# A change to a kernel

A Trainium2 kernel in raw Bass. Each change is traced through the code before it is run; then its result is given, and at the end why.

## The inputs

From the reference program:

~~~python
D_MODEL = 1024
BATCH = 1
SEQ = 1024
DEPTH = 1
MIX_DIM = D_MODEL
RWKV_HEADS = 8
RWKV_HEAD_DIM = 64
RWKV_DIM = RWKV_HEADS * RWKV_HEAD_DIM
LORA_W = 64
LORA_A = 64
LORA_G = 128
DIFF_HEADS = 4
DIFF_HEAD_DIM = 64
DIFF_DIM = DIFF_HEADS * 2 * DIFF_HEAD_DIM
RWKV_COLS = 3 * RWKV_DIM + LORA_W + LORA_A + LORA_G
DIFF_COLS = 3 * DIFF_DIM
IN_COLS = RWKV_COLS + DIFF_COLS
Q_BLOCK = 128
D_FF = 2816
CONV_WIDTH = 3
DECAY_SCALE = math.exp(-0.5)
RWKV_LN_EPS = 64e-5
NORM_EPS = 1e-6
SUBLN_EPS = 1e-5
NEG_INF = -1e30
CHUNK = 64
HEAD_DIM = 64
H_FOX = 8
H_CHK = 8
W_FOX = H_FOX * HEAD_DIM
W_CHK = H_CHK * HEAD_DIM
LEFT_CHUNKS = 8
MAX_REL = 128
N_REL = 2 * MAX_REL + 1
N_BRANCH = 2
D_FF_2 = 4 * D_MODEL
EPS = 1e-6
NEG = -1e30
N_IN = 3 * W_FOX + H_FOX + 3 * W_CHK + N_BRANCH * D_MODEL
SPLITS = tuple(np.cumsum([W_FOX, W_FOX, W_FOX, H_FOX, W_CHK, W_CHK, W_CHK]).tolist())
_drawn_inputs = setup_inputs
def setup_inputs(seed=0):
    out = dict(first_inputs(seed))
    for name, value in second_inputs(seed + 1).items():
        if name != "x":
            out[name + "_2"] = value
    return out
def setup_inputs(seed=0):
    import zlib
    import numpy as np
    out = dict(_drawn_inputs(seed))
    spreads = {}
    factors = {'k_k': 8.0,
     'ln_x_b': 5.452,
     'lambda_q1': 8.0,
     'conv_b': 3.24,
     'norm1_2': 8.0,
     'rel_bias_2': 3.632,
     'norm2_2': 4.076,
     'final_norm_2': 2.673}
    for name, (base, spread) in spreads.items():
        noise = np.random.default_rng([zlib.crc32(name.encode()), seed]).standard_normal(out[name].shape)
        drawn = base * np.exp(spread * noise) if base else spread * noise
        out[name] = __import__('jax').numpy.asarray(drawn.astype(out[name].dtype))
    for name, factor in factors.items():
        out[name] = (out[name] * factor).astype(out[name].dtype)
    return out
~~~

## The kernel

This version passes the check below. Parts that the changes do not touch are left out, as marked.

~~~python
import math
from contextlib import ExitStack
import numpy as np
import concourse.bass as bass
from concourse import mybir
F32 = mybir.dt.float32
F32R = mybir.dt.float32r
ALU = mybir.AluOpType
ACT = mybir.ActivationFunctionType
AX_X = mybir.AxisListType.X
P = 128
T = 1024
D = 1024
KT = D // P
TT = T // P
HALF = 512
RWKV_TILES = 4
# ... lines 18 to 21 left out
FF_TILES = D_FF // P
# ... lines 23 to 36 left out
N_REL = 2 * P + 1
REL = BAND + P - 1
VECTORS = [
# ... lines 40 to 46 stand in the diff
for _name, _tiles in VECTORS:
# ... lines 48 to 55 left out
U_BRANCH = U_QKV2 + 40
U_OUT2 = U_BRANCH + KT
U_UP2 = U_OUT2 + KT
U_END = U_UP2 + FF2_TILES
DOWN1 = FF_TILES // 2
DOWN2 = FF2_TILES // 2
CHUNK = 64
class Steps:
    def __init__(self, sem, names):
        self.sem, self.names, self.at = sem, names, 0
# ... lines 66 to 69 left out
    def done(self, instruction, name):
        assert self.names[self.at % len(self.names)] == name, (name, self.names[self.at % len(self.names)])
        self.at += 1
        instruction.then_inc(self.sem, 1)
    def wait(self, eng, name, j):
        eng.wait_ge(self.sem, j * len(self.names) + (len(self.names) + self.index[name] + 1))
# ... lines 76 to 80 left out
def build_program(nc, a, out):
    ctx = ExitStack()
    with ctx:
        base = 16512
        KB = 1024
        def at(name, offset_kb, shape, dt=F32):
            return nc.alloc_sbuf_tensor_at(name, shape, dt, offset=base + int(offset_kb * KB))
        def sem(name):
            return ctx.enter_context(nc.semaphore(name))
        def dram(name, shape):
            return nc.dram_tensor(name, shape, F32, kind="Internal").ap()
        xh = at("xh", 0, [P, KT, T], F32R)
        xl = at("xl", 32, [P, KT, T], F32R)
        wh = at("wh", 64, [P, 2, KT, P], F32R)
        wl = at("wl", 72, [P, 2, KT, P], F32R)
        wraw = at("wraw", 80, [P, 2, KT, P])
        cols = at("cols", 204, [P, NCOLS])
        ident = at("ident", 205.25, [P, P])
        ones = at("ones", 205.75, [P, P])
        headones = at("headones", 206.25, [P, P])
        small = at("small", 206.75, [P, 64])
        rstd = at("rstd", 144, [P, T])
        src = at("src", 184, [P, 2, T])
        sq = at("sq", 192, [P, 2, T])
        ss = at("ss", 200, [P, T])
# ... lines 106 to 108 left out
        stage = at("stage", 153, [P, 2, T])
# ... lines 110 to 116 left out
        dh = at("dh", 88, [P, 2, D], F32R)
        dl = at("dl", 96, [P, 2, D], F32R)
        fh = at("fh", 148, [P, 2, 2, T], F32R)
        fl = at("fl", 164, [P, 2, 2, T], F32R)
# ... lines 121 to 125 left out
        gates = at("gates", 128, [P, 2, 2, T])
# ... lines 127 to 134 stand in the diff
        residual = dram("residual", (KT, P, T))
        proj1 = dram("proj1", (IN_TILES, P, T))
# ... lines 137 to 143 stand in the diff
        gl = at("gl", 92, [P, T])
# ... lines 145 to 191 left out
        bias = at("bias", 136, [P, 2, T])
# ... lines 193 to 196 left out
        ot = at("ot", 188, [P, T])
        hs = at("hs", 120, [P, 2, T], F32R)
        ls = at("ls", 128, [P, 2, T], F32R)
        qs2 = at("qs2", 88, [P, 2, T], F32R)
        kh2 = at("kh2", 96, [P, 2, T], F32R)
        kl2 = at("kl2", 104, [P, T], F32R)
# ... lines 203 to 209 stand in the diff
        tri_r = at("tri_r", 201.5, [P, P], F32R)
        ident_r = at("ident_r", 202, [P, P], F32R)
# ... lines 212 to 228 left out
        x_sq = sem("x_sq")
        x_lo = sem("x_lo")
        ss_done = sem("ss_done")
        stat_sum = sem("stat_sum")
        stat_root = sem("stat_root")
        rstd_ready = sem("rstd_ready")
        w_loaded = [sem(f"w_loaded{s}") for s in range(2)]
        w_hi = sem("w_hi")
        w_lo = sem("w_lo")
        mm_done = sem("mm_done")
        evac_done = sem("evac_done")
        shift_done = sem("shift_done")
        stage_ready = sem("stage_ready")
        stage_stored = [sem(f"stage_stored{s}") for s in range(2)]
        phase = sem("phase")
        marks = sem("marks")
        def col(name, i, n=1):
            return cols[:, COL[name] + i:COL[name] + i + n]
        def col_at(name, i):
            return cols[:, bass.ds(COL[name] + i, 1)]
        def w_cols(w, col0, rows=D):
            return w[0:rows, bass.ds(col0, P)].rearrange("(k p) c -> p k c", p=P)
        def load_w(sp, n, s, source, first=False):
            if not first:
                sp.wait_ge(w_lo, n - 1)
            sp.dma_start(wraw[:, s, :, :], source).then_inc(w_loaded[s], 16)
        def split_hi(act, n, s, first=False):
# ... lines 256 to 259 left out
        def split_lo(pool, n, s, first=False):
            pool.wait_ge(w_hi, n + 1)
            nc.gpsimd.tensor_tensor(wl[:, s, :, :], wraw[:, s, :, :], wh[:, s, :, :].bitcast(F32),
                                    ALU.subtract).then_inc(w_lo, 1)
        def unit_products(pe, n, s, ready=None, first=False, x=None, before=None):
            hi, lo = x or (xh, xl)
            pe.wait_ge(w_lo, n + 1)
            if not first:
                pe.wait_ge(evac_done, n - 1)
            for kt in range(KT):
                if before is not None:
                    before(kt)
                if ready is not None:
                    pe.wait_ge(x_lo, ready + kt + 1)
                mm = three_products(2 * s, wh[:, s, kt, :], wl[:, s, kt, :], hi[:, kt, :], lo[:, kt, :],
                                    kt == 0, kt == KT - 1)
            mm.then_inc(mm_done, 1)
        def three_products(bank, w_hi_, w_lo_, x_hi_, x_lo_, start, stop):
            for w, x, k in ((w_hi_, x_hi_, 0), (w_hi_, x_lo_, 1), (w_lo_, x_hi_, 2)):
                for h in range(2):
                    mm = nc.tensor.matmul(ps[:, bank + h, :], w, x[:, h * HALF:(h + 1) * HALF],
                                          start=start and k == 0, stop=stop and k == 2)
            return mm
# ... lines 283 to 308 left out
        def prep_dve(dve, r, q, gain, sums=False):
# ... lines 310 to 342 left out
        NBLK = TT
        SQUARINGS = 5
        ROWS = [slice(0, CHUNK), slice(CHUNK, P)]
# ... lines 346 to 373 left out
        def prepare_pe(pe, j, what, first=False):
# ... lines 375 to 399 left out
        def scores_pe(pe, j, first=False):
# ... lines 401 to 828 left out
            out_dve.done(nc.vector.tensor_reduce(y_mean[:, :, :], yb[:, :, :, :], AX_X, ALU.add), "sum")
# ... lines 830 to 935 left out
                self.pool = Steps(sem(f"{kind}_pool"), ["lo"])
# ... lines 937 to 1037 left out
            def done(ins, name):
                at_.split_dve.done(ins, name)
# ... lines 1040 to 1055 left out
        def attention_act(act, at_, j, to, final=False):
# ... lines 1057 to 1111 left out
            def done(ins, name):
                at_.dve.done(ins, name)
# ... lines 1114 to 1193 left out
        def attention_loads(sp, at_, source, tiles, bias_loads=None, before=None):
# ... lines 1195 to 1228 left out
        PAIRS, FOX_PAIRS = 8, 4
        def keys_of(b, n):
            return range(0 if b < FOX_PAIRS else max(0, n - 4), n + 1)
        def groups_of(b, n):
            return range((len(keys_of(b, n)) + 3) // 4)
        def bias_part(b, n):
            size = P * len(keys_of(b, n))
            first = P * (4 - n) if b >= FOX_PAIRS and n < 4 else 0
            return slice(first, first + size)
# ... lines 1238 to 1251 stand in the diff
                        made += count
            assert made == 16 * UNIT, made
# ... lines 1254 to 1266 stand in the diff
            pe, act, dve = ["tv00", "s00", "tv01", "s01"], ["vt00", "vt01", "ex000", "ex001"], ["mx000", "mx001"]
            for b in range(PAIRS):
# ... lines 1269 to 1273 left out
                for n in range(TT):
# ... lines 1275 to 1277 left out
                    if n == 4:
                        act.append(f"ot{b}0")
# ... lines 1280 to 1286 stand in the diff
                        (dve if m else act).extend(f"pt{b}{n}{m}{g}" for g in groups_of(b, n))
# ... lines 1288 to 1302 left out
        a2_pe, a2_act, a2_dve = (Steps(sem(name), names)
                                 for name, names in zip(("a2_pe", "a2_act", "a2_dve"), a2_names()))
# ... lines 1305 to 1310 left out
        hi_stored = [sem(f"hi_stored{s}") for s in range(2)]
# ... lines 1312 to 1319 stand in the diff
        def of_qk(u):
            return u % 12 < 8
# ... lines 1322 to 1325 left out
        def w2_source(u):
            return w_cols(a["w_in_2"], u * P if u < 12 else Q2_COL + (u - 12) * P)
        def stage_free(eng, u):
# ... lines 1329 to 1340 stand in the diff
            if last[0] == "v":
                a2_act.wait(pe, f"vt{last[1:]}", 0)
            else:
                (a2_dve if last[2] == "1" else a2_act).wait(pe, f"pt{last}", 0)
        def a2_program_pe(pe):
            mm = nc.tensor.matmul
            made = [0]
            turns = {4: None, 6: None, 7: None}
            def fill(count):
                for _ in range(count):
                    u, k = divmod(made[0], UNIT)
                    n = U_GATES + u
                    s = n % 2
                    kt, part, h = k // 6, k % 6 // 2, k % 2
                    if k == 0:
                        pe.wait_ge(w_lo, n + 1)
                        pe.wait_ge(evac_done, n)
                    w = (wh, wh, wl)[part]
                    x = (xh, xl, xh)[part]
                    ins = mm(ps[:, 6 + h, :], w[:, s, kt, :], x[:, kt, h * HALF:(h + 1) * HALF],
                             start=kt == 0 and part == 0, stop=kt == KT - 1 and part == 2)
                    if k == UNIT - 1:
                        ins.then_inc(mm_done, 1)
                    made[0] += 1
# ... lines 1365 to 1370 left out
            def scores(b, n):
                if n == 0:
                    pe.wait_ge(a2_loaded, 160 * (b + 1))
                if n:
                    a2_dve.wait(pe, f"mx{b}{n - 1}1", 0)
                elif b:
                    a2_dve.wait(pe, f"mx{b - 1}{TT - 1}1", 0)
# ... lines 1378 to 1396 stand in the diff
                for k in range(4):
# ... lines 1398 to 1400 left out
            def turn(b, n, m, g):
                a2_dve.wait(pe, f"sc{b}{n}{m}", 0)
# ... lines 1403 to 1407 left out
            def outputs(b, pair):
                old, new = keys_of(b, 2 * pair), keys_of(b, 2 * pair + 1)
                for m, eng in ((0, a2_act), (1, a2_dve)):
# ... lines 1411 to 1421 stand in the diff
                    at_ = pair % 2 * 2 * P
# ... lines 1423 to 1435 left out
            for b in range(PAIRS):
                for n in range(TT):
                    if n + 2 < TT:
                        scores(b, n + 2)
                    k = 0
# ... lines 1441 to 1448 stand in the diff
# ... lines 1449 to 1457 left out
        def a2_program_act(act):
# ... lines 1459 to 1465 left out
            def exps(b, n):
                size = P * len(keys_of(b, n))
                for m in range(2):
                    a2_dve.wait(act, f"mx{b}{n}{m}", 0)
                    part = pbuf[:, (TT * b + n) % 3, m, 0:size]
                    a2_act.done(fn(part, part, ACT.Exp, scale=-1.0, bias=negmax2[:, n, m:m + 1],
                                   accum_out=rowsum2[:, n, m:m + 1]), f"ex{b}{n}{m}")
# ... lines 1473 to 1489 stand in the diff
# ... lines 1490 to 1492 left out
                for n in range(TT):
                    if n == 1 and b:
# ... lines 1495 to 1501 stand in the diff
                        turned_copy(act, a2_act, b, n, 0, g)
                    if n + 2 < TT:
                        exps(b, n + 2)
                    for part in range(2):
                        for u in UNIT_ENDS.get((b, n, part), ()):
                            split_hi(act, U_GATES + u + 2, (U_GATES + u) % 2)
# ... lines 1508 to 1516 stand in the diff
            first = keys_of(b, n)[0] + 4 * g
            a2_pe.wait(eng, f"t{b}{n}{m}{g}", 0)
            old = TT // 2 * b + n // 2 - 2
            if old >= 0:
                a2_pe.wait(eng, f"o{old // 4}{old % 4}", 0)
# ... lines 1522 to 1528 left out
        def a2_program_dve(dve):
# ... lines 1530 to 1542 left out
            def begin(b):
                dve.wait_ge(a2_bias, 32 * (b + 1))
                if b >= FOX_PAIRS:
# ... lines 1546 to 1548 left out
                    a2_dve.wait(dve, f"e{b}3", 0)
                maxima(b, 0)
# ... lines 1551 to 1566 stand in the diff
                for n in range(TT):
                    size = P * len(keys_of(b, n))
                    a2_act.wait(dve, f"ex{b}{n}1", 0)
                    a2_dve.done(nc.vector.reciprocal(rowsum2[:, n, :], rowsum2[:, n, :]), f"rl{b}{n}")
                    a2_dve.wait(dve, f"rl{b}{n}", 0)
                    for m in range(2):
                        part = pbuf[:, (TT * b + n) % 3, m, 0:size]
                        a2_dve.done(nc.vector.tensor_scalar(part, part, rowsum2[:, n, m:m + 1], None, ALU.mult),
                                    f"sc{b}{n}{m}")
                    if n + 2 < TT:
# ... lines 1577 to 1588 stand in the diff
        def a2_loads(sp, b):
            j = b % FOX_PAIRS
# ... lines 1591 to 1603 left out
            for m in range(2):
# ... lines 1605 to 1608 left out
                else:
                    sp.dma_start(bias2[:, m, 0:BAND], bass.AP(tensor=row.tensor, offset=row.offset + (P - 1),
# ... lines 1611 to 1617 stand in the diff
                    if n == 5 and b + 1 < PAIRS:
                        if b + 1 == FOX_PAIRS:
                            sp.wait_ge(rel_stored, 16)
                        a2_loads(sp, b + 1)
                    for part in range(2):
                        for u in UNIT_ENDS.get((b, n, part), ()):
                            if u + 3 < 18:
                                load_w(sp, U_GATES + u + 3, (U_GATES + u + 3) % 2, w2_source(QKV2 + u + 3) if u + 3 < 16
                                       else w_cols(a["w_branch"], (u + 3 - 16) * P))
                            a2_store_gate(sp, u)
# ... lines 1628 to 1635 stand in the diff
# ... lines 1636 to 1638 left out
        d_lo = sem("d_lo")
        down_done = sem("down_done")
        down_added = sem("down_added")
# ... lines 1642 to 1656 left out
# ... lines 1657 to 1670 stand in the diff
# ... lines 1671 to 1696 left out
        def load_down(sp, c, d, w):
            sp.wait_ge(d_lo, d + 1)
            sp.dma_start(draw[:, :, :], w[bass.ds(c * 2 * P, 2 * P), :].rearrange("(k p) n -> p k n", p=P))\
                .then_inc(d_loaded, 16)
# ... lines 1701 to 1708 left out
        def down_products(pe, steps, c, d, par):
            pe.wait_ge(d_lo, d + 2)
            steps.wait(pe, "l1", c)
            for m in range(KT):
                if m != 1:
                    pe.wait_ge(down_added, KT * d + max(m - 1, 0) + 1)
                for kt in range(2):
# ... lines 1716 to 1721 stand in the diff
                nc.vector.tensor_tensor(y[:, m, :], bank2(2 + m % 2), y[:, m, :], ALU.add).then_inc(down_added, 1)
                if squares is not None:
                    if m:
                        square_sum_dve(dve, squares + m - 1)
            if squares is not None:
                square_sum_dve(dve, squares + KT - 1)
        def y_squares_act(act, d, q0):
            for m in range(KT):
                act.wait_ge(down_added, KT * d + m + 2)
                square_act(act, q0 + m, y[:, m, :])
# ... lines 1732 to 1734 left out
        ff2_dve = Steps(sem("ff2_dve"), [f"{x}{t}" for t in range(2) for x in ("u", "r", "l")])
        def ff1_dve_chunk(dve, c, par, d=None):
# ... lines 1737 to 1791 left out
        def ff2_dve_chunk(dve, c, par, d=None):
            for t in range(2):
# ... lines 1794 to 1804 left out
                ff2_dve.wait(dve, f"u{t}", c)
# ... lines 1806 to 1809 left out
# ... lines 1810 to 1825 stand in the diff
# ... lines 1826 to 1887 left out
            for u in range(1, QKV2 + 3):
# ... lines 1889 to 1900 left out
                if u == 18:
                    for k in range(2):
                        sp.wait_ge(hi_stored[k], 16 * 4)
                        sp.wait_ge(lo_stored[k], 16 * 4)
                        sp.wait_ge(stage_stored[k], STAGES1 + 16 * 2)
                    sp.wait_ge(fa_stored, 16)
                    a2_loads(sp, 0)
            for k in range(2):
                sp.wait_ge(hi_stored[k], 16 * 8)
# ... lines 1910 to 1917 stand in the diff
                    sp.wait_ge(gated_b, m - 1)
                for b in range(2):
                    sp.dma_start(gates[:, m % 2, b, :], proj2[24 + 8 * b + m]).then_inc(gate_loaded[m % 2], 16)
# ... lines 1921 to 1923 left out
            for kt in range(KT):
# ... lines 1925 to 1929 left out
                sp.dma_start(hres2[:, kt % 2, :], residual[kt]).then_inc(h2_loaded[kt % 2], 16)
# ... lines 1931 to 1933 left out
                else:
                    load_w(sp, n, n % 2, w_cols(a["w_up_2"], (kt + 2 - KT) * P))
# ... lines 1936 to 1949 stand in the diff
                steps.start(pool)
            pool.sem_inc(d_lo, 1)
            nc.gpsimd.memset(ident[:, :], 0.0).then_inc(consts, 1)
            nc.gpsimd.memset(ones[:, :], 1.0).then_inc(consts, 1)
            nc.gpsimd.memset(small[:, 0:1], NORM_EPS).then_inc(consts, 1)
# ... lines 1955 to 2031 left out
            for u in range(QKV2):
                split_lo(pool, U_QKV2 + 2 + u, (U_QKV2 + u) % 2)
                if of_qk(u):
                    c = qk_index(u)
                    pool.wait_ge(hl_hi, c + 1)
                    if c >= 2:
# ... lines 2038 to 2049 stand in the diff
                for k in range(2, 4):
# ... lines 2051 to 2055 left out
        def _(act):
# ... lines 2057 to 2139 left out
            for m in range(KT):
# ... lines 2141 to 2146 left out
                nc.scalar.activation(xh2[:, m, :], merged[:, m % 2, :], ACT.Copy).then_inc(m_hi, 1)
            for kt in range(KT):
                n = U_OUT2 + kt
                split_hi(act, n + 2, n % 2)
# ... lines 2151 to 2178 stand in the diff
                steps.start(pe)
            pe.sem_inc(down_done, 1)
# ... lines 2181 to 2234 left out
            for m in range(KT):
                n = U_BRANCH + m
                s = n % 2
                pe.wait_ge(w_lo, n + 1)
# ... lines 2239 to 2245 stand in the diff
                    mm = three_products(4 * b + 2 * s, wh[:, s, kt, :], wl[:, s, kt, :], xh[:, kt, :], xl[:, kt, :],
                                        kt % 4 == 0, kt % 4 == 3)
                mm.then_inc(mm_done, 1)
            for n in range(U_OUT2, U_UP2):
                unit_products(pe, n, n % 2, x=(xh2, xl2),
# ... lines 2251 to 2281 stand in the diff
                          ff2_dve):
# ... lines 2283 to 2411 left out
            for kt in range(KT):
# ... lines 2413 to 2416 left out
                if kt >= 2:
                    dve.wait_ge(x_sq, 40 + kt - 1)
                    dve.wait_ge(x_lo, r - 1)
                nc.vector.tensor_tensor(src[:, s, :], bank2(n % 2), hres2[:, s, :], ALU.add).then_inc(evac_done, 1)
                prep_dve(dve, r, 40 + kt, "norm2_2", sums=True)
            stat_reciprocal(dve, 5)
# ... lines 2423 to 2440 stand in the diff
    from concourse import bacc
    from concourse.bass_utils import run_bass_kernel_spmd
    arrays = {}
    for name in _NAMES:
        w = np.asarray(inputs[name])
        arrays[name] = np.ascontiguousarray(w.reshape(w.shape[-2:]))
# ... lines 2447 to 2452 stand in the diff
    nc = bacc.Bacc("TRN2", target_bir_lowering=False, num_devices=1)
# ... lines 2454 to 2458 left out
~~~

## The check

Each version is built for the chip and then run in the instruction-level simulator with its race detector on. The run must end, and the outputs must be finite and agree with the reference within bounds. A version can fail by a data race, a semaphore race, a deadlock, NaN or inf, wrong values, a read of memory that it has not written, or a refusal by the build. The simulator fills memory that was never written with NaN and refuses most reads of bytes that still belong to an earlier tile.

## Change 1, to the kernel above

~~~diff
--- before.py
+++ after.py
@@ -40,7 +40,7 @@
     ("ln_attn_pre", KT), ("mu_shift", SHIFTED_TILES), ("w_decay0", 4), ("w_iclr0", 4), ("k_k", 4), ("k_a", 4),
     ("r_k", 4), ("ln_x_w", 4), ("ln_x_b", 4), ("diff_subln", 1), ("ln_attn_post", KT), ("ln_ffn_pre", KT),
     ("conv_w", 3 * 2 * FF_TILES), ("conv_b", 2 * FF_TILES), ("ln_ffn_post", KT), ("norm1_2", KT),
-    ("norm2_2", KT), ("final_norm_2", KT),
+    ("norm2_2", KT),
 ]
 COL = {}
 _at = 0
@@ -127,8 +127,11 @@
         gated = at("gated", 184, [P, 2, T])
         merged = at("merged", 192, [P, 2, T])
         rel = at("rel", 161, [FOX_HEADS, REL])
-        out_tile = at("out_tile", 148, [P, 2, D])
-        token_rstd = at("token_rstd", 156, [P, TT])
+        rt = at("rt", 180, [P, 2, T])
+        token_sq = at("token_sq", 180, [P, D])
+        token_ss = at("token_ss", 196.5, [P, TT])
+        token_rstd = at("token_rstd", 196.75, [P, TT])
+        gain_row = at("gain_row", 200, [P, D])
         ps = ctx.enter_context(nc.psum_tensor("ps", [P, 8, HALF], F32))
         def bank2(slot):
             return ps[:, 2 * slot:2 * slot + 2, :]
@@ -137,7 +140,7 @@
         proj2 = dram("proj2", (40, P, T))
         qk_hi = dram("qk_hi", (16, P, T))
         qk_lo = dram("qk_lo", (16, P, T))
-        parked = dram("parked", (7, P, T))
+        parked = dram("parked", (7, 2, P, T))
         cneg_d = dram("cneg_d", (FOX_HEADS, T))
         rel_d = dram("rel_d", (FOX_HEADS, P, REL))
         wa = at("wa", 88, [P, T])
@@ -203,7 +206,8 @@
         vraw2 = at("vraw2", 108, [P, T])
         vt2 = [at("vt2_0", 112, [P, TT, P]), at("vt2_1", 140, [P, TT, P])]
         pbuf = at("pbuf", 116, [P, 3, 2, T])
-        ost = at("ost", 148, [P, 2, HALF])
+        ost = at("ost", 148, [P, 2, HALF], F32R)
+        ost_lo = at("ost_lo", 157, [P, 2, HALF], F32R)
         pt2 = at("pt2", 161, [P, 2, TT, 2, 2 * P])
         bias2 = at("bias2", 193, [P, 2, T])
         tri = at("tri", 201, [P, P])
@@ -1238,14 +1242,16 @@
         TWO = [[4, 4], [4, 4], [4, 4], [4, 4], [4, 4, 4, 4], [0, 4, 4, 4], [4, 4, 4, 4], [5, 5, 5, 5]]
         THREE = [[8, 8], [8, 8], [8, 8], [0, 8], [8, 8, 8, 8], [8, 0, 4, 4], [5, 5, 5, 5], [5, 5, 5, 5]]
         LEAD = [6, 6]
-        FILL = [[[1, 1], [1, 1], *TWO[2:]], TWO, THREE, THREE, TWO, TWO, TWO, None]
+        ONE = [*TWO[:5], [0, 0, 0, 0], [0, 0, 0, 0], [0, 0, 0, 0]]
+        NONE = [[0, 0]] * 4 + [[0, 0, 0, 0]] * 4
+        FILL = [[[1, 1], [1, 1], *TWO[2:]], THREE, THREE, THREE, TWO, TWO, ONE, NONE]
         UNIT = 6 * KT
         def unit_ends():
             ends, made = {}, sum(LEAD)
             for b in range(PAIRS):
                 for n in range(TT):
                     groups = 2 * len(groups_of(b, n))
-                    for k in range(groups if FILL[b] is not None else 0):
+                    for k in range(groups):
                         count = FILL[b][n][k]
                         for u in range(made // UNIT, (made + count) // UNIT):
                             ends.setdefault((b, n, 2 * k // groups), []).append(u)
@@ -1254,13 +1260,13 @@
             return ends
         UNIT_ENDS = unit_ends()
         def turn_banks():
-            banks, count = {}, 0
+            banks, count, made = {}, 0, sum(LEAD)
             for b in range(PAIRS):
                 for n in range(TT):
-                    for m in range(2):
-                        for g in groups_of(b, n):
-                            banks[b, n, m, g] = 4 if FILL[b] is not None else (4, 6, 7)[count % 3]
-                            count += 1
+                    for k, (m, g) in enumerate((m, g) for m in range(2) for g in groups_of(b, n)):
+                        banks[b, n, m, g] = 4 if made < 16 * UNIT else (4, 6, 7)[count % 3]
+                        made += FILL[b][n][k]
+                        count += 1
             return banks
         TURN_BANK = turn_banks()
         def a2_names():
@@ -1280,7 +1286,9 @@
                     dve += [f"rl{b}{n}", f"sc{b}{n}0", f"sc{b}{n}1"]
                     if more:
                         dve += [f"mx{b}{n + 2}{m}" for m in range(2)]
-                    if b == PAIRS - 1 and n == 5:
+                    if n == 0 and b:
+                        dve.append(f"xl{b - 1}1")
+                    if n == 5:
                         dve.append(f"xl{b}0")
                     for m in range(2):
                         pe += [f"t{b}{n}{m}{g}" for g in groups_of(b, n)]
@@ -1312,8 +1320,6 @@
         lo_stored = [sem(f"lo_stored{s}") for s in range(2)]
         parked_stored = [sem(f"parked_stored{h}") for h in range(2)]
         park_loaded = [sem(f"park_loaded{t}") for t in range(PAIRS - 1)]
-        park_hi = sem("park_hi")
-        park_lo = sem("park_lo")
         QKV2 = 24
         U_GATES = U_QKV2 + QKV2
         STAGES1 = 16 * (IN_TILES // 2) + 1
@@ -1329,12 +1335,10 @@
             k = u % 2
             if u - 2 < 0:
                 eng.wait_ge(stage_stored[k], STAGES1)
-            elif u - 2 < QKV2 and of_qk(u - 2):
+            elif of_qk(u - 2):
                 eng.wait_ge(hl_lo, qk_index(u - 2) + 1)
-            elif u - 2 < QKV2:
+            else:
                 eng.wait_ge(stage_stored[k], STAGES1 + 16 * (v_index(u - 2) // 2 + 1))
-            else:
-                eng.wait_ge(stage_stored[k], STAGES1 + 16 * (4 + (u - 2 - QKV2) // 2 + 1))
         def a2_free_turn(pe, last):
             if last is None:
                 return
@@ -1378,19 +1382,19 @@
                 keys = keys_of(b, n)
                 first, size = keys[0] * P, len(keys) * P
                 q = slice(n * P, (n + 1) * P)
-                for lo in range(0, size, HALF):
-                    hi = min(size, lo + HALF)
-                    k = slice(first + lo, first + hi)
-                    diagonal = b < FOX_PAIRS and hi == size
+                parts = [(lo // HALF, slice(first + lo, first + min(size, lo + HALF))) for lo in range(0, size, HALF)]
+                for m in range(2):
+                    for c, k in parts:
+                        mm(ps[:, 2 * m + c, 0:k.stop - k.start], qs2[:, m, q], kh2[:, m, k], start=True, stop=False)
+                for c, k in parts:
                     for m in range(2):
-                        mm(ps[:, 2 * m + lo // HALF, 0:hi - lo], qs2[:, m, q], kh2[:, m, k], start=True, stop=False)
+                        ins = mm(ps[:, 2 * m + c, 0:k.stop - k.start], qs2[ROWS[m], m, q], kl2[ROWS[m], k],
+                                 start=False, stop=True)
+                if b < FOX_PAIRS:
+                    c, k = parts[-1]
                     for m in range(2):
-                        ins = mm(ps[:, 2 * m + lo // HALF, 0:hi - lo], qs2[ROWS[m], m, q], kl2[ROWS[m], k],
-                                 start=False, stop=True)
-                    if diagonal:
-                        for m in range(2):
-                            ins = mm(ps[:, 2 * m + lo // HALF, hi - lo - P:hi - lo], ident_r[:, :], tri_r[:, :],
-                                     start=False, stop=True, skip_group_check=True)
+                        ins = mm(ps[:, 2 * m + c, k.stop - k.start - P:k.stop - k.start], ident_r[:, :], tri_r[:, :],
+                                 start=False, stop=True, skip_group_check=True)
                 a2_pe.done(ins, f"s{b}{n}")
             def turn_values(b, h):
                 bank = turn_bank(4, f"v{b}{h}")
@@ -1411,11 +1415,9 @@
                     eng.wait(pe, f"pt{b}{2 * pair + 1}{m}{groups_of(b, 2 * pair + 1)[-1]}", 0)
                 a2_act.wait(pe, f"vt{b}1", 0)
                 if pair == 0 and b:
-                    a2_act.wait(pe, f"ot{b - 1}1", 0)
-                elif pair == 2 and b == PAIRS - 1:
+                    a2_dve.wait(pe, f"xl{b - 1}1", 0)
+                elif pair == 2:
                     a2_dve.wait(pe, f"xl{b}0", 0)
-                elif pair == 2:
-                    a2_act.wait(pe, f"ot{b}0", 0)
                 for kb in range(old[0], new[-1] + 1):
                     lo = 0 if kb in old else P
                     hi = 2 * P if kb in new else P
@@ -1441,8 +1443,7 @@
                     for m in range(2):
                         for g in groups_of(b, n):
                             turn(b, n, m, g)
-                            if FILL[b] is not None:
-                                fill(FILL[b][n][k])
+                            fill(FILL[b][n][k])
                             k += 1
                     if n == TT - 1 and b + 1 < PAIRS:
                         pe.wait_ge(a2_loaded, 160 * (b + 2))
@@ -1473,17 +1474,17 @@
             def output(b, h):
                 a2_pe.wait(act, f"o{b}{2 * h + 1}", 0)
                 if b < PAIRS - 1:
-                    act.wait_ge(parked_stored[h], 16 * b)
+                    act.wait_ge(parked_stored[h], 32 * b)
                     to = ost[:, h, :]
                 else:
                     to = xh[:, b, h * HALF:(h + 1) * HALF]
                 a2_act.done(fn(to, ps[:, 5, :], ACT.Copy), f"ot{b}{h}")
             def store(b, h):
+                part = slice(h * HALF, (h + 1) * HALF)
                 a2_act.wait(act, f"ot{b}{h}", 0)
-                act.dma_start(parked[b][:, h * HALF:(h + 1) * HALF], ost[:, h, :]).then_inc(parked_stored[h], 16)
-            def parked_hi(t):
-                act.wait_ge(park_loaded[t], 16)
-                nc.scalar.activation(xh[:, t, :], xl[:, t, :].bitcast(F32), ACT.Copy).then_inc(park_hi, 1)
+                act.dma_start(parked[b, 0][:, part], ost[:, h, :].bitcast(F32)).then_inc(parked_stored[h], 16)
+                a2_dve.wait(act, f"xl{b}{h}", 0)
+                act.dma_start(parked[b, 1][:, part], ost_lo[:, h, :].bitcast(F32)).then_inc(parked_stored[h], 16)
             values(0)
             exps(0, 0)
             for b in range(PAIRS):
@@ -1495,7 +1496,7 @@
                         store(b - 1, 1)
                     if n == 4:
                         output(b, 0)
-                    if n == 5 and b < PAIRS - 1:
+                    if n == 6 and b < PAIRS - 1:
                         store(b, 0)
                     turns = groups_of(b, n)
                     for g in turns:
@@ -1508,9 +1509,6 @@
                     if n == TT - 1 and b + 1 < PAIRS:
                         values(b + 1)
                         exps(b + 1, 0)
-                    if b == PAIRS - 1 and n >= 2:
-                        parked_hi(n - 2)
-            parked_hi(PAIRS - 2)
             output(PAIRS - 1, 1)
         def turned_copy(eng, steps, b, n, m, g):
             count = min(4, len(keys_of(b, n)) - 4 * g)
@@ -1551,16 +1549,27 @@
             def gate_evac(u):
                 n = U_GATES + u
                 dve.wait_ge(mm_done, n + 1)
-                stage_free(dve, QKV2 + u)
-                nc.vector.tensor_tensor(stage[:, u % 2, :], bank2(3), rstd[:, :], ALU.mult).then_inc(evac_done, 1)
+                dve.wait_ge(stage_stored[0], STAGES1 + 16 * (4 + u))
+                nc.vector.tensor_tensor(stage[:, 0, :], bank2(3), rstd[:, :], ALU.mult).then_inc(evac_done, 1)
             def low(b, h):
                 a2_act.wait(dve, f"ot{b}{h}", 0)
-                part = slice(h * HALF, (h + 1) * HALF)
-                a2_dve.done(nc.vector.tensor_tensor(xl[:, b, part], ps[:, 5, :], xh[:, b, part].bitcast(F32),
-                                                    ALU.subtract), f"xl{b}{h}")
+                if b < PAIRS - 1:
+                    dve.wait_ge(parked_stored[h], 32 * b)
+                    lo, hi = ost_lo[:, h, :], ost[:, h, :]
+                else:
+                    part = slice(h * HALF, (h + 1) * HALF)
+                    lo, hi = xl[:, b, part], xh[:, b, part]
+                a2_dve.done(nc.vector.tensor_tensor(lo, ps[:, 5, :], hi.bitcast(F32), ALU.subtract), f"xl{b}{h}")
+            def gate_lo(u):
+                n = U_GATES + u + 2
+                dve.wait_ge(w_hi, n + 1)
+                nc.vector.tensor_tensor(wl[:, n % 2, :, :], wraw[:, n % 2, :, :], wh[:, n % 2, :, :].bitcast(F32),
+                                        ALU.subtract).then_inc(w_lo, 1)
             for s in range(2):
                 dve.wait_ge(hi_stored[s], 16 * 8)
                 dve.wait_ge(lo_stored[s], 16 * 8)
+                dve.wait_ge(stage_stored[s], STAGES1 + 16 * 4)
+            lows = []
             begin(0)
             for b in range(PAIRS):
                 maxima(b, 1)
@@ -1577,12 +1586,18 @@
                         maxima(b, n + 2)
                     for u in UNIT_ENDS.get((b, n, 0), ()):
                         gate_evac(u)
-                    if b == PAIRS - 1 and n == 5:
+                    for u in lows:
+                        gate_lo(u)
+                    lows = []
+                    if n == 0 and b:
+                        low(b - 1, 1)
+                    if n == 5:
                         low(b, 0)
                     for g in groups_of(b, n):
                         turned_copy(dve, a2_dve, b, n, 1, g)
                     for u in UNIT_ENDS.get((b, n, 1), ()):
                         gate_evac(u)
+                    lows += [u for part in range(2) for u in UNIT_ENDS.get((b, n, part), ())]
                     if n == TT - 1 and b + 1 < PAIRS:
                         begin(b + 1)
             low(PAIRS - 1, 1)
@@ -1611,7 +1626,7 @@
                                                               ap=[[REL - 1, P], [1, BAND]])).then_inc(a2_bias, 16)
         def a2_store_gate(sp, u):
             sp.wait_ge(evac_done, U_GATES + u + 1)
-            sp.dma_start(proj2[QKV2 + u], stage[:, u % 2, :]).then_inc(stage_stored[u % 2], 16)
+            sp.dma_start(proj2[QKV2 + u], stage[:, 0, :]).then_inc(stage_stored[0], 16)
         def a2_program_sp(sp):
             for b in range(PAIRS):
                 for n in range(TT):
@@ -1628,8 +1643,9 @@
             sp.wait_ge(mm_done, U_BRANCH)
             for t in range(PAIRS - 1):
                 for h in range(2):
-                    sp.wait_ge(parked_stored[h], 16 * (t + 1))
-                sp.dma_start(xl[:, t, :].bitcast(F32), parked[t]).then_inc(park_loaded[t], 16)
+                    sp.wait_ge(parked_stored[h], 32 * (t + 1))
+                sp.dma_start(xh[:, t, :].bitcast(F32), parked[t, 0]).then_inc(park_loaded[t], 16)
+                sp.dma_start(xl[:, t, :].bitcast(F32), parked[t, 1]).then_inc(park_loaded[t], 16)
         diff = Attention("diff")
         h_loaded = [sem(f"h_loaded{s}") for s in range(2)]
         scaled = sem("scaled")
@@ -1657,14 +1673,15 @@
         m_hi = sem("m_hi")
         m_lo = sem("m_lo")
         h2_loaded = [sem(f"h2_loaded{s}") for s in range(2)]
-        y_loaded = sem("y_loaded")
-        squared = sem("squared")
+        rt_loaded = [sem(f"rt_loaded{s}") for s in range(2)]
+        rt_turned = sem("rt_turned")
+        y_turned = sem("y_turned")
+        gain_loaded = sem("gain_loaded")
         out_sum = sem("out_sum")
         out_root = sem("out_root")
-        gained = sem("gained")
-        out_turned = sem("out_turned")
+        out_rstd = sem("out_rstd")
         out_ready = sem("out_ready")
-        out_stored = [sem(f"out_stored{s}") for s in range(2)]
+        out_stored = sem("out_stored")
         def post_scale(dve, kt, gain):
             nc.vector.scalar_tensor_tensor(out=y[:, kt, :], in0=y[:, kt, :], scalar=col(gain, kt), in1=rstd[:, :],
                                            op0=ALU.mult, op1=ALU.mult).then_inc(scaled, 1)
@@ -1716,6 +1733,55 @@
                     mm = three_products(4 + 2 * (m % 2), dh[:, kt, m * P:(m + 1) * P], dl[:, kt, m * P:(m + 1) * P],
                                         fh[:, par, kt, :], fl[:, par, kt, :], kt == 0, kt == 1)
                 mm.then_inc(down_done, 1)
+        def token_products(pe, steps, c, d, par):
+            pe.wait_ge(d_lo, d + 2)
+            steps.wait(pe, "l1", c)
+            for m in range(TT):
+                if m != 1:
+                    pe.wait_ge(down_added, KT * d + max(m - 1, 0) + 1)
+                t = slice(m * P, (m + 1) * P)
+                for kt in range(2):
+                    mm = three_products(4 + 2 * (m % 2), fh[:, par, kt, t], fl[:, par, kt, t], dh[:, kt, :],
+                                        dl[:, kt, :], kt == 0, kt == 1)
+                mm.then_inc(down_done, 1)
+        def turn_residual(pe, kt):
+            s = kt % 2
+            pe.wait_ge(rt_loaded[s], 16 * (kt // 2 + 1))
+            if kt == 1:
+                pe.wait_ge(stat_root, 6)
+            elif kt:
+                pe.wait_ge(y_turned, kt - 1)
+            for t in range(TT):
+                mm = nc.tensor.transpose(ps[:, 4 + 2 * s + t // 4, t % 4 * P:t % 4 * P + P],
+                                         rt[:, s, t * P:(t + 1) * P], ident[:, :])
+            mm.then_inc(rt_turned, 1)
+        def turned_residual_act(act, kt):
+            act.wait_ge(rt_turned, kt + 1)
+            nc.scalar.activation(y[:, :, kt * P:(kt + 1) * P].rearrange("p (a t) c -> p a t c", a=2),
+                                 bank2(2 + kt % 2).rearrange("p a (t c) -> p a t c", t=4), ACT.Copy)\
+                .then_inc(y_turned, 1)
+        def last_down_add(dve, d):
+            dve.wait_ge(gain_loaded, 16)
+            for m in range(TT + 1):
+                if m < TT:
+                    dve.wait_ge(down_done, KT * d + m + 2)
+                    nc.vector.tensor_tensor(y[:, m, :], bank2(2 + m % 2), y[:, m, :], ALU.add).then_inc(down_added, 1)
+                if m:
+                    t = m - 1
+                    dve.wait_ge(out_root, m)
+                    nc.vector.reciprocal(token_rstd[:, t:t + 1], token_ss[:, t:t + 1]).then_inc(out_rstd, 1)
+                    dve.wait_ge(out_rstd, m)
+                    nc.vector.scalar_tensor_tensor(out=y[:, t, :], in0=y[:, t, :], scalar=token_rstd[:, t:t + 1],
+                                                   in1=gain_row[:, :], op0=ALU.mult, op1=ALU.mult)\
+                        .then_inc(out_ready, 1)
+        def token_roots_act(act, d):
+            for m in range(TT):
+                act.wait_ge(down_added, KT * d + m + 2)
+                nc.scalar.activation(token_sq[:, :], y[:, m, :], ACT.Square, accum_out=token_ss[:, m:m + 1])\
+                    .then_inc(out_sum, 1)
+                act.wait_ge(out_sum, m + 1)
+                nc.scalar.activation(token_ss[:, m:m + 1], token_ss[:, m:m + 1], ACT.Sqrt, bias=small[:, 0:1],
+                                     scale=1.0 / D).then_inc(out_root, 1)
         def down_add(dve, d, squares=None):
             for m in range(KT):
                 dve.wait_ge(down_done, KT * d + m + 2)
@@ -1810,16 +1876,21 @@
                 ff2_dve.wait(dve, f"r{t}", c)
                 ff2_dve.done(nc.vector.tensor_tensor(fl[:, par, t, :], cb[:, 0, :],
                                                      fh[:, par, t, :].bitcast(F32), ALU.subtract), f"l{t}")
-        def ff2_act_chunk(act, c, par, last=False):
+        def ff2_act_chunk(act, c, par, last=False, first=False):
             for t in range(2):
                 n = U_UP2 + 2 * c + t
                 if t:
                     split_down_hi(act, DOWN1 + c)
                 if not last:
                     split_hi(act, n + 2, (U_UP2 + t) % 2)
+                if first:
+                    turned_residual_act(act, 4 * t)
                 ff2_dve.wait(act, f"r{t}", c)
                 act.wait_ge(down_done, KT * (DOWN1 - 1 + c) + 1)
                 ff2_act.done(nc.scalar.activation(fh[:, par, t, :], cb[:, 0, :], ACT.Copy), f"h{t}")
+                if first:
+                    for kt in range(4 * t + 1, 4 * t + 4):
+                        turned_residual_act(act, kt)
         @block.sync
         def _(sp):
             sp.dma_start(cols[:, :], a["vectors"]).then_inc(cols_ready, 16)
@@ -1910,8 +1981,7 @@
                 sp.wait_ge(lo_stored[k], 16 * 8)
                 sp.wait_ge(stage_stored[k], STAGES1 + 16 * 4)
             a2_program_sp(sp)
-            for k in range(2):
-                sp.wait_ge(stage_stored[k], STAGES1 + 16 * 12)
+            sp.wait_ge(stage_stored[0], STAGES1 + 16 * 20)
             a2_pe.wait(sp, f"o{PAIRS - 1}3", 0)
             for m in range(KT):
                 if m >= 2:
@@ -1936,14 +2006,30 @@
             sp.wait_ge(mm_done, U_UP2)
             for s in range(2):
                 sp.wait_ge(src_stored[s], 16 * 16)
-            for kt in range(KT):
-                sp.dma_start(y[:, kt, :], residual[kt]).then_inc(y_loaded, 16)
-            with sp.Fori(0, DOWN2 - 1) as c:
+            sp.wait_ge(x_lo, 32)
+            sp.wait_ge(x_sq, 48)
+            for kt in range(2):
+                sp.dma_start(rt[:, kt, :], residual[kt]).then_inc(rt_loaded[kt], 16)
+            load_down(sp, 0, DOWN1, a["w_down_2"])
+            for k in range(2):
+                load_w(sp, U_UP2 + 2 + k, (U_UP2 + k) % 2, w_cols(a["w_up_2"], (k + 2) * P))
+            for kt in range(2, KT):
+                sp.wait_ge(rt_turned, kt - 1)
+                sp.dma_start(rt[:, kt % 2, :], residual[kt]).then_inc(rt_loaded[kt % 2], 16)
+            sp.wait_ge(stat_root, 6)
+            gain = a["final_gain"]
+            sp.dma_start(gain_row[:, :], bass.AP(tensor=gain.tensor, offset=gain.offset, ap=[[0, P], [1, D]]))\
+                .then_inc(gain_loaded, 16)
+            with sp.Fori(1, DOWN2 - 1) as c:
                 load_down(sp, c, DOWN1 + c, a["w_down_2"])
                 for k in range(2):
                     load_w(sp, U_UP2 + 2 * c + 2 + k, (U_UP2 + k) % 2,
                            w_cols(a["w_up_2"], c * (2 * P) + (k + 2) * P))
             load_down(sp, DOWN2 - 1, DOWN1 + DOWN2 - 1, a["w_down_2"])
+            for t in range(TT):
+                sp.wait_ge(out_ready, t + 1)
+                sp.dma_start(out[t * P:(t + 1) * P, :], y[:, t, :]).then_inc(out_stored, 16)
+            sp.wait_ge(out_stored, 16 * TT)
         @block.gpsimd
         def _(pool):
             for steps in (pre_pool, rw_pool, out_pool, diff.pool):
@@ -2038,12 +2124,6 @@
                         pool.wait_ge(lo_stored[u % 2], 16 * (c // 2))
                     nc.gpsimd.tensor_tensor(ls[:, u % 2, :], stage[:, u % 2, :], hs[:, u % 2, :].bitcast(F32),
                                             ALU.subtract).then_inc(hl_lo, 1)
-            for n in range(U_GATES + 2, U_BRANCH + 2):
-                split_lo(pool, n, n % 2)
-            for t in range(PAIRS - 1):
-                pool.wait_ge(park_hi, t + 1)
-                nc.gpsimd.tensor_tensor(xl[:, t, :], xl[:, t, :].bitcast(F32), xh[:, t, :].bitcast(F32),
-                                        ALU.subtract).then_inc(park_lo, 1)
             for n in range(U_BRANCH + 2, U_UP2 + 2):
                 split_lo(pool, n, n % 2)
             with pool.Fori(0, DOWN2 - 1) as c:
@@ -2151,28 +2231,13 @@
                 prep_act(act, 24 + kt, 40 + kt, "norm2_2", (evac_done, n + 1))
                 act.dma_start(residual[kt], src[:, kt % 2, :]).then_inc(src_stored[kt % 2], 16)
             stat_root_act(act, 5, 3)
-            ff2_act_chunk(act, 0, 0)
+            ff2_act_chunk(act, 0, 0, first=True)
             with act.Fori(0, DOWN2 // 2 - 1) as i:
                 for h in range(2):
                     c = 2 * i + 1 + h
                     ff2_act_chunk(act, c, (1 + h) % 2)
             ff2_act_chunk(act, DOWN2 - 1, 1, last=True)
-            y_squares_act(act, DOWN1 + DOWN2 - 1, 48)
-            act.wait_ge(out_sum, 1)
-            nc.scalar.activation(token_rstd[:, :], ps[:, 6, 0:TT], ACT.Sqrt, bias=small[:, 0:1], scale=1.0 / D)\
-                .then_inc(out_root, 1)
-            act.wait_ge(out_root, 2)
-            for t in range(TT):
-                s = t % 2
-                act.wait_ge(out_turned, t + 1)
-                if t >= 2:
-                    act.wait_ge(out_stored[s], 16 * (t // 2))
-                nc.scalar.activation(out_tile[:, s, :], bank2(s), ACT.Copy, scale=token_rstd[:, t:t + 1])\
-                    .then_inc(out_ready, 1)
-                act.wait_ge(out_ready, t + 1)
-                act.dma_start(out[t * P:(t + 1) * P, :], out_tile[:, s, :]).then_inc(out_stored[s], 16)
-            for s in range(2):
-                act.wait_ge(out_stored[s], 16 * TT // 2)
+            token_roots_act(act, DOWN1 + DOWN2 - 1)
         @block.tensor
         def _(pe):
             for steps in (pre_pe, sc_pe, rw_pe, out_pe, diff.pe, a2_pe):
@@ -2239,7 +2304,7 @@
                 pe.wait_ge(evac_done, n - 1 if m else n)
                 for kt in range(KT):
                     if m == 0 and kt < PAIRS - 1:
-                        pe.wait_ge(park_lo, kt + 1)
+                        pe.wait_ge(park_loaded[kt], 32)
                     elif m == 0:
                         a2_dve.wait(pe, f"xl{PAIRS - 1}1", 0)
                     b = kt // 4
@@ -2251,31 +2316,25 @@
                               before=lambda kt: pe.wait_ge(m_lo, kt + 1) if n == U_OUT2 else None)
             unit_products(pe, U_UP2, U_UP2 % 2, 24)
             stat_products(pe, 48)
-            unit_products(pe, U_UP2 + 1, (U_UP2 + 1) % 2)
-            with pe.Fori(0, DOWN2 // 2 - 1) as i:
+            for k in (1, 2):
+                unit_products(pe, U_UP2 + k, (U_UP2 + k) % 2,
+                              before=lambda kt: turn_residual(pe, 4 * k - 4 + kt // 2) if kt % 2 else None)
+            pe.wait_ge(y_turned, KT)
+            token_products(pe, ff2_dve, 0, DOWN1, 0)
+            unit_products(pe, U_UP2 + 3, (U_UP2 + 3) % 2)
+            def chunk(c, h):
+                for k in range(2):
+                    if k:
+                        token_products(pe, ff2_dve, c - 1, DOWN1 - 1 + c, h)
+                    unit_products(pe, U_UP2 + 2 * c + k, (U_UP2 + k) % 2)
+            chunk(2, 1)
+            with pe.Fori(1, DOWN2 // 2 - 1) as i:
                 for h in range(2):
-                    c = 2 * i + 1 + h
-                    for k in range(2):
-                        if k:
-                            down_products(pe, ff2_dve, c - 1, DOWN1 - 1 + c, h)
-                        unit_products(pe, U_UP2 + 2 * c + k, (U_UP2 + k) % 2)
+                    chunk(2 * i + 1 + h, h)
             c = DOWN2 - 1
             for k in range(2):
                 unit_products(pe, U_UP2 + 2 * c + k, (U_UP2 + k) % 2)
-                down_products(pe, ff2_dve, c - 1 + k, DOWN1 - 1 + c + k, (c - 1 + k) % 2)
-            pe.wait_ge(ss_done, 56)
-            for t in range(TT):
-                mm = nc.tensor.matmul(ps[:, 6, t:t + 1], ss[:, t * P:(t + 1) * P], ones[:, 0:1], start=True,
-                                      stop=True)
-            mm.then_inc(out_sum, 1)
-            pe.wait_ge(gained, KT)
-            for t in range(TT):
-                if t >= 2:
-                    pe.wait_ge(out_ready, t - 1)
-                for kt in range(KT):
-                    mm = nc.tensor.transpose(ps[:, 2 * (t % 2) + kt // 4, kt % 4 * P:kt % 4 * P + P],
-                                             y[:, kt, t * P:(t + 1) * P], ident[:, :])
-                mm.then_inc(out_turned, 1)
+                token_products(pe, ff2_dve, c - 1 + k, DOWN1 - 1 + c + k, (c - 1 + k) % 2)
         @block.vector
         def _(dve):
             for steps in (pre_dve, sc_dve, rw_dve, out_dve, diff.dve, diff.split_dve, a2_dve, ff1_dve,
@@ -2423,18 +2482,13 @@
             for s in range(2):
                 dve.wait_ge(src_stored[s], 16 * 16)
             ff2_dve_chunk(dve, 0, 0)
-            dve.wait_ge(y_loaded, 16 * KT)
+            dve.wait_ge(y_turned, KT)
             with dve.Fori(0, DOWN2 // 2 - 1) as i:
                 for h in range(2):
                     c = 2 * i + 1 + h
                     ff2_dve_chunk(dve, c, (1 + h) % 2, DOWN1 - 1 + c)
             ff2_dve_chunk(dve, DOWN2 - 1, 1, DOWN1 + DOWN2 - 2)
-            down_add(dve, DOWN1 + DOWN2 - 1, 48)
-            dve.wait_ge(out_root, 1)
-            nc.vector.reciprocal(token_rstd[:, :], token_rstd[:, :]).then_inc(out_root, 1)
-            for kt in range(KT):
-                nc.vector.tensor_scalar(y[:, kt, :], y[:, kt, :], col("final_norm_2", kt), None, ALU.mult)\
-                    .then_inc(gained, 1)
+            last_down_add(dve, DOWN1 + DOWN2 - 1)
 _NAMES = ["x", "w_in", "w_decay_up", "w_iclr_up", "w_gate_up", "w_out", "w_up", "w_down", "w_in_2",
           "w_out_2", "w_up_2", "w_down_2"]
 def kernel(**inputs):
@@ -2447,6 +2501,7 @@
     packed = [np.asarray(inputs[name]).reshape(tiles, P) for name, tiles in VECTORS]
     arrays["vectors"] = np.ascontiguousarray(np.concatenate(packed).T)
     arrays["lambdas"] = np.stack([np.asarray(inputs[f"lambda_{k}"]).reshape(-1) for k in ("q1", "k1", "q2", "k2")])
+    arrays["final_gain"] = np.asarray(inputs["final_norm_2"]).reshape(1, D)
     arrays["forget_bias"] = np.asarray(inputs["forget_bias_2"]).reshape(FOX_HEADS, 1)
     arrays["w_branch"] = np.concatenate([np.asarray(inputs[f"w_branch_{k}_2"])[0] for k in "ab"])
     arrays["rel_bias"] = np.ascontiguousarray(np.asarray(inputs["rel_bias_2"])[0, :, ::-1])
~~~

### Trace

1. Hunks in order.
- `VECTORS` drops `final_norm_2`, so `cols` narrows.
- New or moved tiles: `rt` and `token_sq` at 180, `token_ss` 196.5, `token_rstd` 196.75, `gain_row` 200, `ost_lo` 157. `ost` becomes F32R and `parked` holds two planes.
- `FILL`, `unit_ends`, `turn_banks` and `a2_names` change. `park_hi` and `park_lo` go.
- `stage_free` is simplified, the products in `scores` are reordered, and `outputs` waits on `xl` steps.
- `output`/`store` park high and low parts, with `parked_stored` in steps of 32.
- DVE gains `gate_lo`, which increments `w_lo`. `gate_evac` uses only `stage[:, 0]`.
- SP loads parked data into both `xh` and `xl`.
- The tail becomes token-major: `token_products`, `turn_residual`, `turned_residual_act`, `last_down_add`, `token_roots_act`, SP output stores.
- Pool loses the gate `split_lo` loop and the parked subtraction.

2. Fill counts. `UNIT = 48`, and `made` starts at 12. Pair 0 adds 2+2+8+8+16+12+16+20 = 84, giving 96. `THREE` adds 16+16+16+8+32+16+20+20 = 144, so pairs 1 to 3 reach 528. Two `TWO` pairs reach 720, and `ONE` adds 48 for 768 = 16*48. The assertion holds.

3. Can a unit end in the middle of an m=1 fill, so that PE waits for an evacuation that DVE places after a later turn? The ends are 48 (b0 n4 k3), 96 (b0 n7 k3), 144 (b1 n2 k1), 192 (b1 n5 k0), 240 (b1 n7 k3). Later ones repeat, then 576 and 624, with 768 at b6 n4 k3. Each ends exactly at the end of a fill call, and no m=1 end has another group's turn after it. This closes.

4. Parking. `ost_lo` spans 157 to 161 KiB, which is `stage` slot 1. Gates now use slot 0 only, and DVE first waits `stage_stored[s]` for `STAGES1 + 16 * 4`. For b=1, `output` waits 32, which is both DMAs of b=0. `low(b, 0)` at n=5 follows `ot{b}0` at n=4, and the store at n=6 waits for `xl{b}0`. `low(b-1, 1)` at n=0 precedes the store at n=1. The branch products wait `park_loaded[kt]` for 32, both planes. SP writes `xh`/`xl` only after `mm_done >= U_BRANCH`. No cycle or overlap appears here.

5. Scores. Bank `2*m+c` gets one `start=True` product before its low product and diagonal product. The 64-row products of m=0 and m=1 go to different banks. The sums are unchanged.

6. Turn banks 6 and 7 open at b6 n5, after unit 15. Whether `turn_bank` waits for that unit's evacuation stands in left-out lines. The former code made the same move onto these banks at pair 7, so nothing is concluded from it.

7. `w_lo` before this change had one incrementer in this stretch: `split_lo` on Pool, in queue order. Now `gate_lo(u)` on DVE does `dve.wait_ge(w_hi, n + 1)` and increments `w_lo` for `n = U_GATES + u + 2`. Pool still makes the earlier ones: `for u in range(QKV2): split_lo(pool, U_QKV2 + 2 + u, ...)` ends with `U_GATES + 1`. The first DVE one is `U_GATES + 2`.

8. Is DVE's first increment ordered after Pool's last? `gate_lo(0)` runs at b0 n5, since unit 0 ends at n4. It follows `maxima(0, 7)` and waits `w_hi >= U_GATES + 3`. The load behind that high part waits `w_lo >= U_GATES + 1`, meaning Pool finished `U_GATES`, not `U_GATES + 1`. Unit 0 on PE also waits only for `w_lo >= U_GATES + 1`. Unit 1, which would require Pool's last split, starts at b0 n5 k1, after the scores that DVE needs.

9. Do other waits give the order? DVE waits `hi_stored` and `lo_stored` at 16*8. The last qk tile is u=19, while Pool's split of `U_GATES + 1` is at u=23. The `stage_stored` wait covers tile u=23, whose weights Pool split at u=21. SP's event for unit 0 calls `load_w` for `U_GATES + 3`, which waits `w_lo >= U_GATES + 2`, but `gate_lo(0)` does not depend on that load. None of these reaches Pool's final split. `split_hi` has left-out waits; its printed role concerns raw data and the freed `wh` slot, and neither need name the other slot's Pool split.

10. Consequence. The value `U_GATES + 2` can be reached by Pool's `U_GATES + 1` or by DVE's `U_GATES + 2`. The waits of unit 1 and of `load_w(U_GATES + 3)` use that value. If Pool were late, PE would read an unwritten low slot 1 and the DMA would overwrite `wraw` slot 1 while Pool reads it. The Trainium skill's architecture page says that engines run in parallel and synchronise only through semaphores, so lateness is not excluded by position in time.

11. The hand-back from DVE to Pool: the split of `U_BRANCH + 2` needs `w_hi` for it, following branch products that wait for `xl71`. That comes after `gate_lo(15)` on DVE. This side is ordered.

12. Tail. `rt` covers 180 to 188 and meets `src`; SP waits `src_stored`, `x_lo >= 32` and `x_sq >= 48`. Turns 0 to 3 sit in unit `U_UP2+1` and 4 to 7 in `U_UP2+2`. Banks 6 and 7 at kt=1 wait `stat_root >= 6`, and turn 7 waits `y_turned >= 6`, which ACT supplies after `h1` without needing later PE work.

13. `token_products` gives [token, D] with `fh` stationary and `dh` moving. For `DOWN2 = 16`, chunks 1 and 2 are peeled, the loop covers 3 to 14, and 15 closes. SP's peeled load c=0 matches. `gain_row` over `ss` waits `stat_root >= 6`. `token_ss` and `token_rstd` are each written before use through `out_sum`, `out_root` and `out_rstd`. No fault is found here.

14. Weighing. Values, fills and the new tail hold together. The weak place is the Pool-to-DVE handover of `w_lo`, where step 9 finds no ordering edge. It lies early in the second block and would be reported as increments from two engines that one wait cannot tell apart. The expected failure is in the semaphore check; a hidden wait in `split_hi` is the main way to escape it.

Verdict before the run: it fails with a semaphore race (chance of passing: 39 in 100).

### Result

The version failed with a semaphore race.

~~~text
SemaphoreRace: DVE (I-17113) increments semaphore 119:w_lo from 105 to 106 and is not ordered after SP (I-572)'s wait for it >= 105, which can be met by Pool (I-1374) (incremented it to 105) and also by this update: on hardware the wait may pass after either.
~~~

## Trying a fix

Step 10 found this: Pool's split of U_GATES + 1 brings w_lo to 105, SP's load_w of U_GATES + 3 waits for 105, and DVE's gate_lo(0) makes 106 unordered after either. DVE must wait for Pool's increment; gate_lo is where the handover happens.

~~~diff
--- before.py
+++ after.py
@@ -1563,4 +1563,5 @@
             def gate_lo(u):
                 n = U_GATES + u + 2
+                dve.wait_ge(w_lo, n)
                 dve.wait_ge(w_hi, n + 1)
                 nc.vector.tensor_tensor(wl[:, n % 2, :, :], wraw[:, n % 2, :, :], wh[:, n % 2, :, :].bitcast(F32),
~~~

For u = 0 the new wait asks for U_GATES + 2, which Pool alone can supply, so DVE's 106 follows Pool's 105. Later calls wait for DVE's own count. Pool's last split needs only projection work issued before this attention, so no cycle is expected. The return of w_lo to Pool looks ordered, as step 11 says. The rewritten tail and left-out waits may still hide a second fault. Chance of passing: 77 in 100.

The patched version passed the check.

The run confirms that one wait removes the race and shows no second fault; the patched version was not run on a chip. The patch cures the fault. It gives up only the chance for `gate_lo(0)` to overlap Pool's split of `U_GATES + 1`. For later calls DVE's own increments already meet the wait. The forecast's claim about what Pool's last split needs rests partly on left-out lines.

## Why change 1 failed

An increment that a wait did not count, but that could meet it in place of one it counted, must be ordered after that wait, or after the increments it counted. The message reports that DVE's update to 106 is not ordered after SP's wait for 105, and that this update could meet the wait as well as Pool's. Before the change Pool made both increments in queue order, so the order came for free.

The overview page says engines run in parallel and synchronise only through semaphores. A chip could therefore overwrite `wraw` slot 0 under Pool, or multiply with the stale `wl` slot 0 (not run).

The trace in hindsight. The verdict before the run was right. Steps 7 to 9 decided it, and step 10 names the value and the very load, `U_GATES + 3`, in the message.

Step 10 is false where it says "PE would read an unwritten low slot 1 and the DMA would overwrite `wraw` slot 1". The message gives `U_GATES` = 103, so the tile is 104 and the load 106, both slot 0. There `wl` still holds the low part of tile 102, so it is stale and not unwritten.

Step 9 left a doubt over unseen waits in `split_hi`; the result settles that they give no such order. Step 6 rests on the left-out `turn_bank`, and step 11 partly on left-out loads and the left-out waits of `split_hi`. The patched version keeps both places and passed.

To carry over. When part of a counted semaphore's increments moves to another engine, check that the new engine's first increment is ordered, directly or through other waits, after the old engine's last one, or else after every wait that counts that last one. A wait on the data it consumes may prove only the split before that.
